# A change to a kernel

A Trainium2 kernel in raw Bass. Each change is traced through the code before it is run; then its result is given, and at the end why.

## The inputs

From the reference program:

~~~python
D_MODEL = 1024
BATCH = 1
SEQ = 512
DEPTH = 2
GRID_W = 64
CTX_LEN = 256
N_MIXERS = 2
N_FNET_LAYERS = (DEPTH + 1) // 2
N_RWKV_LAYERS = DEPTH // 2
N_VRES_LAYERS = N_RWKV_LAYERS - 1
FNET_GROUPS = 4
FNET_GROUP_DIM = D_MODEL // FNET_GROUPS
HEAD_SIZE = 64
N_HEADS = D_MODEL // HEAD_SIZE
D_DECAY_LORA = 64
D_AAA_LORA = 64
D_MV_LORA = 32
D_GATE_LORA = 128
N_DIRS = 2
N_EXPERTS = 16
D_EXPERT = 1024
CAPACITY_FACTOR = 2
NORM_EPS = 1e-6
LNX_EPS = 64e-5
CHUNK = 128
D_MIX = D_MODEL
GMLP_HEADS = 4
GMLP_HEAD_DIM = 64
GMLP_W = GMLP_HEADS * GMLP_HEAD_DIM
SSD_HEADS = 6
SSD_HEAD_DIM = 64
SSD_W = SSD_HEADS * SSD_HEAD_DIM
SSD_GROUPS = 2
SSD_STATE = 64
SSD_CONV = 4
SSD_XBC = SSD_W + 2 * SSD_GROUPS * SSD_STATE
MLA_HEADS = 6
MLA_NOPE = 64
MLA_ROPE = 32
MLA_V = 64
MLA_W = MLA_HEADS * MLA_V
MLA_Q_RANK = 384
MLA_KV_RANK = 256
ROPE_BASE = 10000.0
D_FF = 4 * D_MODEL
EPS = 1e-6
IN_WIDTHS = (2 * GMLP_W, SSD_W, SSD_XBC, SSD_HEADS, MLA_Q_RANK, MLA_KV_RANK, MLA_ROPE)
def setup_inputs(seed=0):
    out = dict(first_inputs(seed))
    for name, value in second_inputs(seed + 1).items():
        if name != "x":
            out[name + "_2"] = value
    return out
def setup_inputs(seed=0):
    import zlib
    import numpy as np
    out = dict(_drawn_inputs(seed))
    spreads = {}
    factors = {'ada_b': 3.055,
     'fnet_bo': 8.0,
     'rw_w1': 3.51,
     'rw_w2': 3.481,
     'rw_lnx_b': 8.0,
     'gmlp_v_norm_g_2': 8.0,
     'gmlp_b_s_2': 8.0,
     'ssd_conv_b_2': 2.832,
     'ssd_norm_g_2': 4.084,
     'mla_q_norm_g_2': 8.0,
     'mla_kv_norm_g_2': 8.0,
     'final_norm_g_2': 2.816}
    for name, (base, spread) in spreads.items():
        noise = np.random.default_rng([zlib.crc32(name.encode()), seed]).standard_normal(out[name].shape)
        drawn = base * np.exp(spread * noise) if base else spread * noise
        out[name] = __import__('jax').numpy.asarray(drawn.astype(out[name].dtype))
    for name, factor in factors.items():
        out[name] = (out[name] * factor).astype(out[name].dtype)
    return out
~~~

## The kernel

This version passes the check below. Parts that the changes do not touch are left out, as marked.

~~~python
import math
from contextlib import ExitStack
import numpy as np
import concourse.bass as bass
from concourse import mybir
F32 = mybir.dt.float32
F32R = mybir.dt.float32r
ALU = mybir.AluOpType
ACT = mybir.ActivationFunctionType
AX = mybir.AxisListType.X
P = 128
D = 1024
KT = D // P
TX, TC = 512, 256
TA = TX + TC
SEGS = ((0, TX), (TX, TC))
XSEG = ((0, TX),)
NE = 16
CAPX, CAPC = 2 * TX // NE, 2 * TC // NE
SLOT = 2048
NSLOT = 8
CH = 64
NCHX, NCHC = TX // CH, TC // CH
NCH = NCHX + NCHC
LEVELS = 6
STREAMS = ("kk", "kka0", "kka1", "kd0", "kd1", "lw0", "lw1", "v", "r", "g")
VEC_PARTS = {}
STOP = None
def vec_layout():
    off, at = 0, {}
# ... lines 31 to 35 left out
        at[name] = off
        off += n
    return at, off
VEC, NVEC = vec_layout()
def weight_plan(a):
    plan = []
    def cols(name, src, width=256):
# ... lines 43 to 103 left out
def build(nc, a, out, table):
    marks = {}
    ctx = ExitStack()
    with ctx:
        def sb(name, shape):
            return ctx.enter_context(nc.sbuf_tensor(name, shape, F32))
        def semaphore(name):
# ... lines 111 to 115 left out
        X, X_r = both("X", [P, KT, TA])
        H, H_r = both("H", [P, KT, TA])
        ring, ring_r = both("ring", [P, NSLOT, SLOT])
        vec = sb("vec", [P, NVEC])
        ident = sb("ident", [P, P])
        ones = sb("ones", [P, P])
        bones = sb("bones", [P, P])
        id64 = sb("id64", [P, 64])
        iota = sb("iota", [P, 64])
# ... lines 125 to 131 left out
        ps = ctx.enter_context(nc.psum_tensor("ps", [P, 8, 512], F32))
        dram = {s: nc.dram_tensor(f"st_{s}", (P, KT, TA), F32).ap() for s in STREAMS}
# ... lines 134 to 144 left out
        sems = {
            "T": semaphore("tensor_done"), "V": semaphore("vector_done"),
            "A": semaphore("scalar_done"), "G": semaphore("pool_done"),
            "const": semaphore("constants_loaded"), "out": semaphore("output_stored"),
        }
        for i in range(NSLOT):
            sems[f"slot{i}"] = semaphore(f"weight_slot_{i}_loaded")
        for i in range(5):
            sems[f"st{i}"] = semaphore(f"stage_tile_{i}_stored_by_pool")
            sems[f"sa{i}"] = semaphore(f"stage_tile_{i}_stored_by_scalar")
        for i in range(2):
            sems[f"ld{i}"] = semaphore(f"chunk_buffer_{i}_loaded")
        sems["aux"] = semaphore("stage_constants_loaded")
        tensor_done, vector_done, scalar_done, pool_done = (sems[e] for e in "TVAG")
        inputs_in, constants_in, output_out = sems["const"], sems["aux"], sems["out"]
        count = dict.fromkeys(sems, 0)
        waited = {}
        def did(e, ins, name=None, by=1):
            count[e] += by
            if name is not None:
                assert name not in marks, name
                marks[name] = (e, count[e])
        def at(step):
            e, v = table.get(step, ("T", 1)) if not table else table[step]
            return sems[e], v
        def later(eng, step):
            e, v = table.get(step, ("T", 1)) if not table else table[step]
            fresh = waited.get((eng.engine, e), 0) < v
            if fresh:
                waited[eng.engine, e] = v
            return fresh
        def own(eng, e):
            waited[eng.engine, e] = count[e]
            return sems[e], count[e]
        def phase(eng, e, name):
            marks[f"ph.{name}.{e}"] = (e, count[e])
            for other in "TVAG":
                if other != e and table and table[f"ph.{name}.{other}"][1] > 0:
                    if later(eng, f"ph.{name}.{other}"):
                        eng.wait_ge(*at(f"ph.{name}.{other}"))
        owner = [None] * 8
        nbank = [0]
        def bank(pe, key):
            b = nbank[0] % 8
            nbank[0] += 1
# ... lines 190 to 195 stand in the diff
        def tile(eng, key):
            if later(eng, key):
                eng.wait_ge(*at(key))
            return ps[:, table["bank." + key][1] if table else 0, :]
        plan = weight_plan(a)
        place = {name: (i % NSLOT, src.shape if src is not None else None) for i, (name, src) in enumerate(plan)}
        def weight(pe, name, of=ring):
            if later(pe, "w." + name):
                pe.wait_ge(*at("w." + name))
            s, (rows, cols) = place[name]
# ... lines 206 to 239 stand in the diff
        NEXT = {"moe0": "n1", "post": "m1", "moe1": "fg", "wout0": "n30", "mlp0": "n21", "wout1": "n31", "mlp1": "end"}
        EARLY = list(NEXT.values()) if STOP is None else list(NEXT.values())[:-1]
        def residual_scalar(act, tag, segs, norm, tiles=range(KT)):
            w = sum(s[1] for s in segs)
            for m in tiles if norm in EARLY else ():
                if later(act, f"{tag}.x{m}"):
                    act.wait_ge(*at(f"{tag}.x{m}"))
                did(A_, act.activation(H[:, m, 0:w], X[:, m, 0:w], ACT.Square).then_inc(scalar_done, 1), f"{norm}.sq{m}")
        def norm_sum(dve, norm, k, w):
# ... lines 249 to 252 left out
            did(V, dve.tensor_tensor(H[:, 0, 0:w], H[:, 0, 0:w], H[:, k, 0:w], ALU.add).then_inc(vector_done, 1))
# ... lines 254 to 256 left out
        def norm_scalar(act, tag, segs, n, shift):
            w = sum(s[1] for s in segs)
            rs = small_rs
            for k in range(KT) if tag not in EARLY else ():
                did(A_, act.activation(H[:, k, 0:w], X[:, k, 0:w], ACT.Square).then_inc(scalar_done, 1), f"{tag}.sq{k}")
# ... lines 262 to 264 left out
            if shift:
                for k in range(KT):
                    if later(act, f"{tag}.g{k}"):
                        act.wait_ge(*at(f"{tag}.g{k}"))
                    for i, (s0, sn) in enumerate(segs):
# ... lines 270 to 272 left out
        def norm_tensor(pe, tag, segs):
            if later(pe, f"{tag}.sum"):
                pe.wait_ge(*at(f"{tag}.sum"))
            for s0, sn in segs:
                b = bank(pe, f"{tag}.ss{s0}")
                did(T_, pe.matmul(b[:, 0:sn], ones[:, :], H[:, 0, s0:s0 + sn], start=True, stop=True).then_inc(tensor_done, 1), f"{tag}.ss{s0}")
        def norm_vector(dve, tag, segs, gain, shift):
# ... lines 280 to 283 left out
            for step in [f"free.{tag}.ss{s0}" for s0, _ in segs]:
                if later(dve, step):
                    dve.wait_ge(*at(step))
# ... lines 287 to 324 left out
        def ada_vector(dve, i):
# ... lines 326 to 335 left out
            for n in range(2):
                sc = ada[:, 24 * n + 8:24 * n + 16, :]
                g = vec[:, VEC["norm_g"] + 16 * i + 8 * n:VEC["norm_g"] + 16 * i + 8 * n + 8]
                did(V, dve.scalar_tensor_tensor(gsc[:, n, :, :], sc, 1.0,
                                                g.unsqueeze(2).to_broadcast([P, KT, 2]), ALU.add, ALU.mult).then_inc(vector_done, 1), f"gsc{i}.{n}")
            dve.wait_ge(*own(dve, V))
        def part(dve, i, n):
            t = tile(dve, f"ada{i}.{n}")
            o = VEC["ada_b"] + 48 * i + 12 * n
            did(V, dve.tensor_tensor(ada[:, 12 * n:12 * n + 12, :], t[:, 0:24].rearrange("p (m c) -> p m c", c=2),
                                     vec[:, o:o + 12].unsqueeze(2).to_broadcast([P, 12, 2]), ALU.add).then_inc(vector_done, 1), f"free.ada{i}.{n}")
# ... lines 347 to 451 left out
        def experts_tensor(pe, i, gather, spread):
# ... lines 453 to 495 left out
            for e in range(NE):
                xs = XS((e // 4) % 2)
                def first(nm):
# ... lines 499 to 824 left out
        def rw_vector(dve):
# ... lines 826 to 872 left out
            for m in range(KT):
# ... lines 874 to 883 left out
                else:
                    if later(dve, "s.lw1.4"):
                        dve.wait_ge(*at("s.lw1.4"))
                    if later(dve, "s.lw1.5"):
                        dve.wait_ge(*at("s.lw1.5"))
                    if later(dve, "s.lw1.6"):
                        dve.wait_ge(*at("s.lw1.6"))
                    if later(dve, "s.lw1.7"):
                        dve.wait_ge(*at("s.lw1.7"))
# ... lines 893 to 901 left out
                did(V, dve.scalar_tensor_tensor(ST[0], KS[m % 2], col("kk", m), RN, ALU.mult, ALU.mult).then_inc(vector_done, 1))
# ... lines 903 to 910 left out
        def rw_scalar(act):
            def store_decay(n):
# ... lines 913 to 915 left out
                did(f"sa{n % 4}", act.dma_start(*stored(f"lw{d}", m, n % 4, TA)).then_inc(sems[f"sa{n % 4}"], 16), f"s.lw{d}.{m}", by=16)
            def store_keys(m):
                if later(act, f"kout.{m}"):
                    act.wait_ge(*at(f"kout.{m}"))
                for s, stream in enumerate(("kk", "kka0", "kka1", "kd0", "kd1")):
                    did(f"sa{s}", act.dma_start(*stored(stream, m, s, TA)).then_inc(sems[f"sa{s}"], 16), f"s.{stream}.{m}", by=16)
# ... lines 922 to 940 left out
            for m in range(KT):
# ... lines 942 to 944 left out
                for s0, sn in SEGS:
                    t = tile(act, f"k.{m}.{s0}")
                    did(A_, act.activation(KS[m % 2][:, s0:s0 + sn], t[:, 0:sn], ACT.Copy).then_inc(scalar_done, 1), f"free.k.{m}.{s0}")
                marks[f"ks.{m}"] = (A_, count[A_])
                act.wait_ge(*own(act, A_))
                if m:
                    for step in [f"kn.{m - 1}.{s0}" for s0, _ in SEGS]:
                        if later(act, step):
                            act.wait_ge(*at(step))
                did(A_, act.activation(SQ, KS[m % 2], ACT.Square, scale=col("kk", m)).then_inc(scalar_done, 1), f"ksq.{m}")
# ... lines 955 to 966 left out
            if later(act, f"s.kd1.{KT - 1}"):
                act.wait_ge(*at(f"s.kd1.{KT - 1}"))
            if later(act, f"s.kd0.{KT - 1}"):
                act.wait_ge(*at(f"s.kd0.{KT - 1}"))
            if later(act, f"s.kka1.{KT - 1}"):
                act.wait_ge(*at(f"s.kka1.{KT - 1}"))
            if later(act, f"s.kka0.{KT - 1}"):
                act.wait_ge(*at(f"s.kka0.{KT - 1}"))
            if later(act, f"s.kk.{KT - 1}"):
                act.wait_ge(*at(f"s.kk.{KT - 1}"))
            n = 0
            for tag in ("v", "r", "g"):
                if tag == "g":
                    lora("lg", 0, ACT.Sigmoid, XSEG)
                for m in range(KT):
# ... lines 982 to 985 left out
                    for s0, sn in SEGS if tag == "v" else XSEG:
                        t = tile(act, f"{tag}.{m}.{s0}")
                        did(A_, act.activation(ST[s][:, s0:s0 + sn], t[:, 0:sn], ACT.Copy).then_inc(scalar_done, 1), f"free.{tag}.{m}.{s0}")
                    marks[f"{tag}o.{m}"] = (A_, count[A_])
                    n += 1
        def rw_pool(pool):
            def store(stream, m, s, w, after):
                if later(pool, after):
                    pool.wait_ge(*at(after))
                did(f"st{s}", pool.dma_start(*stored(stream, m, s, w)).then_inc(sems[f"st{s}"], 16), f"s.{stream}.{m}", by=16)
# ... lines 996 to 1003 left out
            for s in range(4):
                pool.wait_ge(sems[f"st{s}"], count[f"st{s}"])
            for step in [f"s.{x}.{KT - 1}" for x in ("kk", "kka0", "kka1", "kd0", "kd1")]:
                if later(pool, step):
                    pool.wait_ge(*at(step))
        LD = H[:, :, :].rearrange("p k t -> p (k t)").rearrange("p (b s n) -> p b s n", b=2, s=6)
# ... lines 1010 to 1017 left out
        BK = [take_scr(KT, 2, CH) for _ in range(2)]
        AR = [[take_scr(KT, 2, CH) for _ in range(2)],
# ... lines 1020 to 1023 left out
        SC = [take_scr(NE, 128), held(0, 0, NE, 128)]
        NM4 = [take_scr(LEVELS * 8, CH), None]
        NM = [[NM4[0][:, 8 * l:8 * l + 8, :] for l in range(LEVELS)],
              [held(1 + l // 4, (l % 4) * 512, 8, CH) for l in range(LEVELS)]]
        XI, XT, GT, QB = ([take_scr(8, CH), held(3, 512 * n, 8, CH)] for n in range(4))
        BKT = [take_scr(NE, CH), held(2, 1024, NE, CH)]
        SV = [take_scr(NE, CH), held(4, 0, NE, CH)]
        ZS = [take_scr(8, CH) for _ in range(2)]
        MD = take_scr(2, 128)
        LM = take_scr(2, LEVELS * CH)
        RST = take_scr(512)
        PT = take_scr(4, 8)
        def units():
            for step in range(NCH):
                pair = []
                for d in range(2):
                    s = step - NCHC
                    if s < 0:
                        c = NCHX + (step if d == 0 else NCHC - 1 - step)
                    else:
                        c = s if d == 0 else NCHX - 1 - s
                    pair.append((2 * step + d, d, c, s >= 0, s < NCHX // 2))
                yield pair
        def rows(q):
            return slice(64 * q, 64 * q + 64)
        def odd(t, q):
            return t.rearrange("p (j q) c -> p j q c", q=2)[:, :, q, :]
        def pairs(t):
            return t[:, 0:256].rearrange("p (j c) -> p j c", c=CH)
        def chunk_streams(d, img):
# ... lines 1054 to 1084 stand in the diff
                    if later(act, f"til{u - 1}"):
                        act.wait_ge(*at(f"til{u - 1}"))
                if later(act, f"cs{u}"):
                    act.wait_ge(*at(f"cs{u}"))
                did(A_, act.activation(EM, EM, ACT.Exp).then_inc(scalar_done, 1))
                did(A_, act.activation(EN, CS, ACT.Exp, scale=-1.0).then_inc(scalar_done, 1))
                did(A_, act.activation(EP, CS, ACT.Exp).then_inc(scalar_done, 1), f"exps{u}")
            steps = list(units())
            did("sa0", act.dma_start(RST, a["rst"]).then_inc(sems["sa0"], 16), by=16)
            did("sa0", act.dma_start(MD[:, :, :], a["md"].rearrange("p (d c) -> p d c", d=2)).then_inc(sems["sa0"], 16), by=16)
            did("sa0", act.dma_start(LM[:, :, :], a["lm"].rearrange("p (d c) -> p d c", d=2)).then_inc(sems["sa0"], 16), "wkvc", by=16)
            for u, d, c, img, first in steps[0]:
                for n, s in chunk_streams(d, False):
                    did(f"sa{1 + d}", act.dma_start(LD[:, d, n, :].rearrange("p (k t) -> p k t", t=CH),
                                                dram[s][:, :, c * CH:c * CH + CH]).then_inc(sems[f"sa{1 + d}"], 16), by=16)
                marks[f"ld{u}"] = (f"sa{1 + d}", count[f"sa{1 + d}"])
            exps(*steps[0][0])
# ... lines 1102 to 1110 stand in the diff
                            t = tile(act, f"G{u}.{l}.{g}")
                            did(A_, act.activation(GT[d][:, 4 * g:4 * g + 4, :], pairs(t), ACT.Copy).then_inc(scalar_done, 1), f"free.G{u}.{l}.{g}")
                    if n + 1 < len(steps) and l >= 4:
                        exps(*steps[n + 1][l - 4])
                for u, d, c, img, first in pair:
                    for g in range(2):
                        t = tile(act, f"Q{u}.{g}")
                        did(A_, act.activation(QB[d][:, 4 * g:4 * g + 4, :], pairs(t), ACT.Copy).then_inc(scalar_done, 1), f"free.Q{u}.{g}")
                for u, d, c, img, first in pair:
                    for g in range(2):
                        t = pairs(tile(act, f"S{u}.{g}"))
                        for q in range(2):
                            did(A_, act.activation(odd(SV[d][rows(1 - q), 8 * g:8 * g + 8, :], q), t[rows(1 - q)], ACT.Copy).then_inc(scalar_done, 1))
                        marks[f"free.S{u}.{g}"] = (A_, count[A_])
        def wkv_vector(dve):
            did(V, dve.memset(ZS[0][:, :, :], 0.0).then_inc(vector_done, 1))
            did(V, dve.memset(ZS[1][:, :, :], 0.0).then_inc(vector_done, 1), "z0")
# ... lines 1128 to 1130 left out
            def v3(t):
                return t.rearrange("p (j t) -> p j t", t=CH)
            def flat(t):
                return t.rearrange("p j t -> p (j t)")
            def scan(u, d, c, img, first):
                if later(dve, f"ld{u}"):
                    dve.wait_ge(*at(f"ld{u}"))
                ld = LD[:, d]
                cs, lw = (CS, ld[:, 4, :]) if d == 0 else (CS[:, ::-1], ld[:, 4, ::-1])
                did(V, dve.tensor_tensor_scan(cs, RST, lw, 0.0, ALU.mult, ALU.add).then_inc(vector_done, 1))
                dve.wait_ge(*own(dve, V))
                did(V, dve.tensor_tensor(EM, CS, ld[:, 4, :], ALU.subtract).then_inc(vector_done, 1), f"cs{u}")
            def tildes(u, d, c, img, first):
                ld = LD[:, d]
# ... lines 1145 to 1150 left out
                did(V, dve.scalar_tensor_tensor(r[:, :, 0, :], v3(ld[:, 2, :]), -1.0, v3(EM), ALU.mult, ALU.mult).then_inc(vector_done, 1))
                if img:
                    did(V, dve.tensor_tensor(r[:, :, 1, :], v3(ld[:, 5, :]), v3(EP), ALU.mult).then_inc(vector_done, 1))
                for q in range(2):
                    did(V, dve.tensor_tensor(b[rows(q), :, 1 - q, :], v3(ld[rows(q), 3, :]), v3(EN[rows(q)]), ALU.mult).then_inc(vector_done, 1))
                    did(V, dve.tensor_tensor(b[rows(q), :, q, :], v3(ld[rows(q), 0, :]), v3(EN[rows(q)]), ALU.mult).then_inc(vector_done, 1))
                e = CH - 1 if d == 0 else 0
                did(V, dve.tensor_copy(PT[:, u % 4, :], v3(EP)[:, :, e]).then_inc(vector_done, 1), f"til{u}")
            steps = list(units())
            for un in steps[0]:
                scan(*un)
                tildes(*un)
            idb = id64[:, :].unsqueeze(1).to_broadcast([P, 8, CH])
            for n, pair in enumerate(steps):
# ... lines 1165 to 1175 stand in the diff
                    did(V, dve.tensor_tensor(XI[d][:, :, :], NM[d][0], idb, ALU.add).then_inc(vector_done, 1), f"xi{u}.0.0")
                    marks[f"xi{u}.0.1"] = marks[f"xi{u}.0.0"]
# ... lines 1178 to 1189 stand in the diff
                            t = pairs(tile(dve, f"P{u}.{l}.{g}"))
                            x = XI[d][:, 4 * g:4 * g + 4, :]
                            did(V, dve.tensor_tensor(x, t, x, ALU.add).then_inc(vector_done, 1), f"xi{u}.{l}.{g}")
                            marks[f"free.P{u}.{l}.{g}"] = (V, count[V])
                        if l < LEVELS - 1:
                            dve.wait_ge(*own(dve, V))
                            for g in range(2):
                                did(V, dve.transpose(flat(XT[d][:, 4 * g:4 * g + 4, :]),
                                                     flat(XI[d][:, 4 * g:4 * g + 4, :])).then_inc(vector_done, 1), f"xt{u}.{l}.{g}")
                    if n + 1 < len(steps):
                        if l >= 4:
                            tildes(*steps[n + 1][l - 4])
                        if l in (3, 4):
                            scan(*steps[n + 1][l - 3])
                if img:
                    for u, d, c, img, first in pair:
                        for g in range(2):
                            t = pairs(tile(dve, f"Y{u}.{g}"))
                            y = YA[:, 4 * g:4 * g + 4, c * CH:c * CH + CH]
                            ins = dve.tensor_copy(y, t) if first else dve.tensor_tensor(y, t, y, ALU.add)
                            did(V, ins.then_inc(vector_done, 1), f"free.Y{u}.{g}")
                for u, d, c, img, first in pair:
                    for g in range(2):
                        t = pairs(tile(dve, f"Z{u}.{g}"))
                        z = ZS[d][:, 4 * g:4 * g + 4, :]
                        did(V, dve.tensor_tensor(z, t, z, ALU.add).then_inc(vector_done, 1), f"free.Z{u}.{g}")
                dve.wait_ge(*own(dve, V))
                for u, d, c, img, first in pair:
                    z = ZS[d][:, :, :]
                    did(V, dve.tensor_tensor(z, z, PT[:, u % 4, :].unsqueeze(2).to_broadcast([P, 8, CH]), ALU.mult).then_inc(vector_done, 1), f"zn{u}")
        def wkv_tensor(pe):
            def each(g):
                return [(j, q, slice((j % 4) * CH, (j % 4) * CH + CH)) for j in range(4 * g, 4 * g + 4) for q in range(2)]
            for pair in units():
                for u, d, c, img, first in pair:
                    bk, ar = BK[d], AR[(u // 2) % 2][d]
                    if later(pe, f"til{u}"):
                        pe.wait_ge(*at(f"til{u}"))
# ... lines 1228 to 1230 left out
                    for g in range(2):
                        for q in range(2):
# ... lines 1233 to 1236 left out
                            did(T_, ins.then_inc(tensor_done, 1), f"A{u}.{2 * g + q}")
# ... lines 1238 to 1250 left out
                for l in range(1, LEVELS):
                    for u, d, c, img, first in pair:
                        if later(pe, f"nm{u}.{l}"):
                            pe.wait_ge(*at(f"nm{u}.{l}"))
                        for g in range(2):
# ... lines 1256 to 1258 left out
                            for j, q, o in each(g):
                                ins = pe.matmul(b[rows(q), o], NM[d][l][rows(q), j, :], XT[d][rows(q), j, :],
                                                start=True, stop=True)
                            did(T_, ins.then_inc(tensor_done, 1), f"G{u}.{l}.{g}")
                    for u, d, c, img, first in pair:
                        for g in range(2):
# ... lines 1265 to 1267 left out
                            if later(pe, f"xi{u}.{l - 1}.{g}"):
                                pe.wait_ge(*at(f"xi{u}.{l - 1}.{g}"))
                            for j, q, o in each(g):
                                ins = pe.matmul(b[rows(q), o], GT[d][rows(q), j, :], XI[d][rows(q), j, :],
                                                start=True, stop=True)
                            did(T_, ins.then_inc(tensor_done, 1), f"P{u}.{l}.{g}")
                for u, d, c, img, first in pair:
                    ar = AR[(u // 2) % 2][d]
                    if later(pe, f"free.V{u}.0"):
                        pe.wait_ge(*at(f"free.V{u}.0"))
                    if later(pe, f"free.V{u}.1"):
                        pe.wait_ge(*at(f"free.V{u}.1"))
                    for step in [f"zn{u - 2}"] if u >= 2 else []:
                        if later(pe, step):
                            pe.wait_ge(*at(step))
                    for g in range(2):
# ... lines 1284 to 1290 stand in the diff
                    for g in range(2):
                        b = bank(pe, f"S{u}.{g}")
                        if later(pe, f"free.Q{u}.{g}"):
                            pe.wait_ge(*at(f"free.Q{u}.{g}"))
                        if later(pe, f"xi{u}.{LEVELS - 1}.{g}"):
                            pe.wait_ge(*at(f"xi{u}.{LEVELS - 1}.{g}"))
                        for j, q, o in each(g):
                            ins = pe.matmul(b[rows(q), o], XI[d][rows(q), j, :], QB[d][rows(q), j, :], start=True, stop=True)
                        did(T_, ins.then_inc(tensor_done, 1), f"S{u}.{g}")
                if img:
                    for u, d, c, img, first in pair:
                        ar = AR[(u // 2) % 2][d]
                        for g in range(2):
                            b = bank(pe, f"Y{u}.{g}")
                            if later(pe, f"free.S{u}.{g}"):
# ... lines 1306 to 1311 stand in the diff
                for u, d, c, img, first in pair:
                    for g in range(2):
                        b = bank(pe, f"Z{u}.{g}")
                        if later(pe, f"free.S{u}.{g}"):
                            pe.wait_ge(*at(f"free.S{u}.{g}"))
                        if later(pe, f"free.T{u}.1"):
                            pe.wait_ge(*at(f"free.T{u}.1"))
                        for j, q, o in each(g):
                            ins = pe.matmul(b[rows(q), o], BKT[d][:, 2 * j + q, :], SV[d][:, 2 * j + q, :],
                                            start=True, stop=True)
                        did(T_, ins.then_inc(tensor_done, 1), f"Z{u}.{g}")
            for n in range(5):
                marks[f"wf.hold.{n}"] = (T_, count[T_])
        PL = [S(4096 + 2560 * b, 5, 512) for b in range(4)]
        PW = [[S(14336 + 2560 * b + 512 * n, 512) for n in range(5)] for b in range(2)]
        def post_pool(pool):
            for m in range(KT):
# ... lines 1329 to 1335 left out
                did(G_, pool.tensor_tensor(YC, YC, BV, ALU.add).then_inc(pool_done, 1))
                pool.wait_ge(*own(pool, G_))
                did(G_, pool.tensor_tensor(YA[:, m, :], YC, PL[m % 4][:, 4, :], ALU.mult).then_inc(pool_done, 1), f"yo.{m}")
# ... lines 1339 to 1374 left out
        def post_scalar(act):
            def loads(m):
                for n, s in enumerate(("r", "kd0", "kd1", "v", "g")):
                    did(f"sa{m % 4}", act.dma_start(PL[m % 4][:, n, :], dram[s][:, m, 0:TX]).then_inc(sems[f"sa{m % 4}"], 16), by=16)
                marks[f"pl.{m}"] = (f"sa{m % 4}", count[f"sa{m % 4}"])
# ... lines 1380 to 1410 left out
        def post_tensor(pe):
            def one(key, src, after=None):
# ... lines 1413 to 1416 left out
                did(T_, pe.matmul(b, bones[:, :], src, start=True, stop=True).then_inc(tensor_done, 1), key)
# ... lines 1418 to 1424 left out
            linear_tensor(pe, "wo", "wo", lambda k, s0, sn: YA[:, k, s0:s0 + sn], XSEG, lambda k: f"yo.{k}")
# ... lines 1426 to 1442 left out
        def mla_pool(pool, l):
            did("aux", pool.dma_start(TR[HR, :, :], a["rope"].rearrange("p (s t) -> p s t", s=2)).then_inc(constants_in, 16), by=16)
            did("aux", pool.dma_start(NEG, a["neg"]).then_inc(constants_in, 16), f"mlac{l}", by=16)
# ... lines 1446 to 1887 left out
        def ssd_vector(dve, l):
# ... lines 1889 to 1960 left out
            for c in range(4):
# ... lines 1962 to 1965 left out
                for g in range(2):
                    dd = DEC[rows(g), 1, 6 * c + 3 * g:6 * c + 3 * g + 3].unsqueeze(2).to_broadcast([64, 3, 64])
                    did(V, dve.tensor_tensor(STT_[rows(g), :].rearrange("p (h c) -> p h c", c=64),
                                             HS[rows(g), c, :].rearrange("p (h c) -> p h c", c=64), dd, ALU.mult).then_inc(vector_done, 1))
# ... lines 1970 to 1973 left out
            for m in range(3):
# ... lines 1975 to 1977 left out
                for q in range(2):
                    if later(dve, f"{t0}ea{2 * m + q}"):
                        dve.wait_ge(*at(f"{t0}ea{2 * m + q}"))
                    did(V, dve.tensor_tensor(MIX[rows(q), 2 + m, :], to[rows(q), :], ABS[rows(q), 2 * m + q, :], ALU.mult).then_inc(vector_done, 1))
# ... lines 1982 to 2062 left out
        def mlp_scalar(act, l):
            t0 = f"i{l}."
            slots = mlp_slots(l)
            def high_weights(j):
# ... lines 2067 to 2069 left out
                if j >= 2:
                    if later(act, "wf." + slots[j - 2][4]):
                        act.wait_ge(*at("wf." + slots[j - 2][4]))
                did(A_, act.activation(WHI[j % 2], ring[:, place[name][0], :], ACT.Copy).then_inc(scalar_done, 1), f"wh.{name}")
            high_weights(0)
            for k in range(KT):
                did(A_, act.activation(HHI[:, k, :], H[:, k, 0:TX], ACT.Copy).then_inc(scalar_done, 1), f"{t0}hh{k}")
            high_weights(1)
            for j, (half, kind, i, n, name) in enumerate(slots):
                if kind == 1:
# ... lines 2080 to 2085 left out
                    for f in (16 * half + 2 * i, 16 * half + 2 * i + 1):
                        if later(act, f"{t0}rl{f}"):
                            act.wait_ge(*at(f"{t0}rl{f}"))
                        if half and f == 16:
                            if later(act, f"wf.{slots[15][4]}"):
                                act.wait_ge(*at(f"wf.{slots[15][4]}"))
                        did(A_, act.activation(HBH[:, f % 16, :], RL[:, f % 2, :], ACT.Copy).then_inc(scalar_done, 1), f"{t0}hbh{f}")
# ... lines 2093 to 2096 left out
        def mlp_vector(dve, l):
            t0 = f"i{l}."
            slots = mlp_slots(l)
            def low_weights(j):
# ... lines 2101 to 2104 left out
                did(V, dve.tensor_tensor(ring_r[:, at_slot, :], ring[:, at_slot, :], WHI[j % 2].bitcast(F32), ALU.subtract).then_inc(vector_done, 1), f"ws.{name}")
            low_weights(0)
            for k in range(KT):
                if later(dve, f"{t0}hh{k}"):
                    dve.wait_ge(*at(f"{t0}hh{k}"))
                did(V, dve.tensor_tensor(H_r[:, k, 0:TX], H[:, k, 0:TX], HHI[:, k, :].bitcast(F32), ALU.subtract).then_inc(vector_done, 1), f"{t0}hl{k}")
            low_weights(1)
            for j, (half, kind, i, n, name) in enumerate(slots):
# ... lines 2113 to 2127 left out
        def stages():
            names = ["ada0", "n0", "fnet", "m0", "moe0", "ada1", "n1", "rw", "wkv", "post", "m1", "moe1", "fg"]
            for l in range(2):
                names += [f"n2{l}", f"mla{l}", f"gmlp{l}", f"ssd{l}", f"wout{l}", f"n3{l}", f"mlp{l}"]
            names = names[:names.index(STOP) + 1] if STOP else names
            return names + ["end"]
        def vgain(name, i):
# ... lines 2135 to 2140 stand in the diff
                pe.wait_ge(*at("const"))
            for st in stages():
                if st in ("ada0", "ada1"):
                    ada_tensor(pe, int(st[3]))
                elif st in ("n0", "m0", "n1"):
                    norm_tensor(pe, st, SEGS)
                elif st == "m1" or st == "fg" or st[:2] in ("n2", "n3") or st == "end":
                    norm_tensor(pe, st, XSEG)
                elif st == "fnet":
                    fnet_tensor(pe)
                elif st[:3] == "moe":
                    moe_tensor(pe, int(st[3]))
                elif st == "rw":
                    rw_tensor(pe)
                elif st == "wkv":
                    wkv_tensor(pe)
                elif st == "post":
                    post_tensor(pe)
                elif st[:3] == "mla":
                    mla_tensor(pe, int(st[3]))
                elif st[:4] == "gmlp":
                    gmlp_tensor(pe, int(st[4]))
                elif st[:3] == "ssd":
                    ssd_tensor(pe, int(st[3]))
                elif st[:4] == "wout":
                    l = int(st[4])
                    linear_tensor(pe, f"wo{l}", f"i{l}.wout", lambda k, s0, sn: MIX[:, k, s0:s0 + sn], XSEG,
                                  lambda k: f"i{l}.mix")
                elif st[:3] == "mlp":
                    mlp_tensor(pe, int(st[3]))
                if st not in ("ada0", "ada1", "end"):
                    phase(pe, T_, st)
        @block.vector
        def _(dve):
# ... lines 2175 to 2179 left out
            if later(dve, "const"):
                dve.wait_ge(*at("const"))
            did(V, dve.tensor_scalar(small[:, 32:40], vec[:, VEC["ka"]:VEC["ka"] + 8], -1.0, 1.0, ALU.mult, ALU.add).then_inc(vector_done, 1))
            for st in stages():
# ... lines 2184 to 2189 left out
                elif st == "fg":
                    norm_vector(dve, st, XSEG, vgain("final_g", 0), False)
                    dve.wait_ge(*own(dve, V))
                    for k in range(KT):
                        did(V, dve.tensor_copy(X[:, k, 0:TX], H[:, k, 0:TX]).then_inc(vector_done, 1))
# ... lines 2195 to 2198 left out
                elif st == "end":
                    if STOP is None:
                        norm_vector(dve, st, XSEG, vgain("fin2", 0), False)
                    else:
# ... lines 2203 to 2207 left out
                        did(V, dve.tensor_copy(H[:, :, 0:TX], X[:, :, 0:TX]).then_inc(vector_done, 1))
# ... lines 2209 to 2233 left out
        def _(act):
            if later(act, "const"):
                act.wait_ge(*at("const"))
            if later(act, "eps"):
                act.wait_ge(*at("eps"))
            did(A_, act.activation(csil[:, :, 0:2], vec[:, VEC["c"]:VEC["c"] + 16].rearrange("p (k c) -> p k c", c=2),
                                   ACT.Silu).then_inc(scalar_done, 1), "csil")
            for st in stages():
                if st in ("n0", "m0", "n1"):
                    norm_scalar(act, st, SEGS, KT, (0,) if st[0] == "n" else (24,))
                elif st == "m1":
                    norm_scalar(act, st, XSEG, KT, (24,))
                elif st == "fg" or st[:2] in ("n2", "n3") or st == "end":
                    norm_scalar(act, st, XSEG, KT, None)
                elif st == "fnet":
                    fnet_scalar(act)
                elif st[:3] == "moe":
                    moe_scalar(act, int(st[3]))
                elif st == "rw":
                    rw_scalar(act)
                elif st == "wkv":
                    wkv_scalar(act)
                elif st == "post":
                    post_scalar(act)
                elif st[:3] == "mla":
                    mla_scalar(act, int(st[3]))
                elif st[:4] == "gmlp":
                    gmlp_scalar(act, int(st[4]))
                elif st[:3] == "ssd":
                    ssd_scalar(act, int(st[3]))
                elif st[:4] == "wout":
                    residual_scalar(act, f"wo{st[4]}", XSEG, NEXT[st])
                elif st[:3] == "mlp":
                    mlp_scalar(act, int(st[3]))
                if st not in ("ada0", "ada1", "end"):
                    phase(act, A_, st)
                    act.wait_ge(*own(act, A_))
        @block.gpsimd
        def _(pool):
            for st in stages():
                if st[:3] == "moe":
                    moe_pool(pool, int(st[3]))
                elif st == "rw":
                    rw_pool(pool)
                elif st == "wkv":
                    wkv_pool(pool)
                elif st == "post":
                    post_pool(pool)
                elif st[:3] == "mla":
                    mla_pool(pool, int(st[3]))
                elif st[:4] == "gmlp":
                    gmlp_pool(pool, int(st[4]))
                elif st[:3] == "ssd":
                    ssd_pool(pool, int(st[3]))
                if st not in ("ada0", "ada1", "end"):
                    phase(pool, G_, st)
                    if count[G_]:
                        pool.wait_ge(*own(pool, G_))
# ... lines 2292 to 2296 left out
def constants():
# ... lines 2298 to 2311 left out
    c["iota"] = np.tile(np.arange(64), (P, 1))
    e = np.arange(NE)[:, None, None]
    pair = 2 * np.arange(8)[None, :, None] + (i // 64)[None, None]
# ... lines 2315 to 2339 left out
def layout(x):
# ... lines 2341 to 2354 left out
    vecs = np.zeros((P, NVEC), np.float32)
# ... lines 2356 to 2375 left out
def kernel(**inputs):
# ... lines 2377 to 2379 left out
    table = {}
    for _ in range(2):
        nc = bacc.Bacc("TRN2", target_bir_lowering=False, num_devices=1)
        aps = {k: nc.dram_tensor(f"in_{k}", v.shape, mybir.dt.from_np(v.dtype), kind="ExternalInput").ap()
               for k, v in arrays.items()}
        out = nc.dram_tensor("outT", (D, TX), F32, kind="ExternalOutput").ap()
        table = build(nc, aps, out, table)
    r = run_bass_kernel_spmd(nc, [{f"in_{k}": v for k, v in arrays.items()}], core_ids=[0])
    return np.ascontiguousarray(r.results[0]["outT"].T)[None]
~~~

## The check

Each version is built for the chip and then run in the instruction-level simulator with its race detector on. The run must end, and the outputs must be finite and agree with the reference within bounds. A version can fail by a data race, a semaphore race, a deadlock, NaN or inf, wrong values, a read of memory that it has not written, or a refusal by the build. The simulator fills memory that was never written with NaN and refuses most reads of bytes that still belong to an earlier tile. The race detector takes semaphore waits and drains, with what follows from them, as order. Queue order serves between TensorE's matmuls and transposes, except in the row-tile case below; on another engine it does not order a compute instruction's write after an earlier compute instruction's read, whatever the distance. It also counts as data races, when nothing orders them, two engines on one PSUM bank and 32-partition quadrant, reads included; two matmuls from different row tiles of one tiling mode into one bank and quadrant; and two Pool instructions in which different Q7 cores both read or both write the same 16 partitions, the cores being counted from each operand's start partition. A wait on an engine's compute instruction covers its earlier compute instructions. Most reads of SBUF or PSUM bytes last written under another tensor's name are refused, padding included.

## Change 1, to the kernel above

~~~diff
--- before.py
+++ after.py
@@ -190,6 +190,8 @@
             if owner[b] is not None:
                 if later(pe, "free." + owner[b]):
                     pe.wait_ge(*at("free." + owner[b]))
+                if "also." + owner[b] in table and later(pe, "also." + owner[b]):
+                    pe.wait_ge(*at("also." + owner[b]))
             owner[b] = key
             marks["bank." + key] = ("bank", b)
             return ps[:, b, :]
@@ -206,34 +208,24 @@
             n = max(1, rows // P)
             return of[0:min(P, rows), s, 0:n * cols].rearrange("p (k c) -> p k c", c=cols)
         block = ctx.enter_context(nc.Block())
-        @block.sync
-        def _(sp):
-            def load(dst, src, name):
-                did("const", sp.dma_start(dst, src).then_inc(inputs_in, 16), by=16)
-            load(vec[:, :], a["vecs"], "c")
-            load(ident[:, :], a["ident"], "c")
-            load(bones[:, :], a["bones"], "c")
-            load(id64[:, :], a["id64"], "c")
-            load(iota[:, :], a["iota"], "c")
-            load(X[:, :, 0:TX], a["xT"].rearrange("(k p) t -> p k t", p=P), "c")
-            load(X[:, :, TX:TA], a["ctxT"].rearrange("(k p) t -> p k t", p=P), "c")
-            marks["const"] = ("const", count["const"])
-            for i, (name, src) in enumerate(plan):
-                if STOP is not None and not table.get("wf." + name) and table:
-                    break
-                if src is None:
-                    continue
-                if i >= NSLOT:
-                    if later(sp, "wf." + plan[i - NSLOT][0]):
-                        sp.wait_ge(*at("wf." + plan[i - NSLOT][0]))
-                rows, cols = src.shape
-                n = max(1, rows // P)
-                dst = ring[0:min(P, rows), i % NSLOT, 0:n * cols].rearrange("p (k c) -> p k c", c=cols)
-                did(f"slot{i % NSLOT}", sp.dma_start(dst, src.rearrange("(k p) c -> p k c", p=min(P, rows))).then_inc(sems[f"slot{i % NSLOT}"], 16), "w." + name, by=16)
-            if later(sp, "final"):
-                sp.wait_ge(*at("final"))
-            did("out", sp.dma_start(out.rearrange("(k p) t -> p k t", p=P), H[:, :, 0:TX]).then_inc(output_out, 16), by=16)
-            sp.wait_ge(sems["out"], 16)
+        def wkv_loads(sp):
+            for step in [f"s.{x}.{KT - 1}" for x in ("kk", "kka0", "kka1", "kd0", "kd1")]:
+                if later(sp, step):
+                    sp.wait_ge(*at(step))
+            for m in range(4, KT):
+                for step in (f"s.lw1.{m}", f"s.v.{m}", f"s.r.{m}", f"s.g.{m}"):
+                    if later(sp, step):
+                        sp.wait_ge(*at(step))
+            for pair in list(units())[1:]:
+                for u, d, c, img, first in pair:
+                    if later(sp, f"til{u - 2}"):
+                        sp.wait_ge(*at(f"til{u - 2}"))
+                    if later(sp, f"V{u - 2}.1"):
+                        sp.wait_ge(*at(f"V{u - 2}.1"))
+                    for n, s in chunk_streams(d, img):
+                        did(f"ld{d}", sp.dma_start(LD[:, d, n, :].rearrange("p (k t) -> p k t", t=CH),
+                                                   dram[s][:, :, c * CH:c * CH + CH]).then_inc(sems[f"ld{d}"], 16), by=16)
+                    marks[f"ld{u}"] = (f"ld{d}", count[f"ld{d}"])
         V, A_, T_, G_ = "V", "A", "T", "G"
         def col(name, i):
             return vec[:, VEC[name] + i:VEC[name] + i + 1]
@@ -1054,31 +1046,21 @@
             names = [f"kd{d}", "v", "kk", f"kka{d}", f"lw{d}"] + (["r"] if img else [])
             return sorted(enumerate(names), key=lambda x: x[0] != 4)
         def wkv_pool(pool):
-            def loads(u, d, c, img, first):
-                if u >= 2:
-                    if later(pool, f"til{u - 2}"):
-                        pool.wait_ge(*at(f"til{u - 2}"))
-                    if later(pool, f"V{u - 2}.1"):
-                        pool.wait_ge(*at(f"V{u - 2}.1"))
-                for n, s in chunk_streams(d, img):
-                    did(f"ld{d}", pool.dma_start(LD[:, d, n, :].rearrange("p (k t) -> p k t", t=CH),
-                                                          dram[s][:, :, c * CH:c * CH + CH]).then_inc(sems[f"ld{d}"], 16), by=16)
-                marks[f"ld{u}"] = (f"ld{d}", count[f"ld{d}"])
             steps = list(units())
             if later(pool, "wkvc"):
                 pool.wait_ge(*at("wkvc"))
             for n, pair in enumerate(steps):
                 for l in range(LEVELS):
                     for u, d, c, img, first in pair:
-                        if later(pool, f"sc{u}.3"):
-                            pool.wait_ge(*at(f"sc{u}.3"))
-                        for q in range(2):
-                            did(G_, pool.tensor_tensor(
-                                NM[d][l][rows(1 - q)], odd(SC[d][rows(1 - q)], q)[:, :, 0:CH],
-                                LM[rows(1 - q), d, l * CH:l * CH + CH].unsqueeze(1).to_broadcast([64, 8, CH]), ALU.mult).then_inc(pool_done, 1))
-                        marks[f"nm{u}.{l}"] = (G_, count[G_])
-                    if n + 1 < len(steps) and l in (2, 3):
-                        loads(*steps[n + 1][l - 2])
+                        if later(pool, f"also.A{u}.3"):
+                            pool.wait_ge(*at(f"also.A{u}.3"))
+                        if n and later(pool, f"P{u - 2}.{LEVELS - 1}.1"):
+                            pool.wait_ge(*at(f"P{u - 2}.{LEVELS - 1}.1"))
+                        if l == 0 and n and later(pool, f"xi{u - 2}.0.0"):
+                            pool.wait_ge(*at(f"xi{u - 2}.0.0"))
+                        did(G_, pool.tensor_tensor(
+                            NM[d][l], odd(SC[d], 1)[:, :, 0:CH],
+                            LM[:, d, l * CH:l * CH + CH].unsqueeze(1).to_broadcast([P, 8, CH]), ALU.mult).then_inc(pool_done, 1), f"nm{u}.{l}")
         def wkv_scalar(act):
             def exps(u, d, c, img, first):
                 if u:
@@ -1102,9 +1084,23 @@
             exps(*steps[0][1])
             for n, pair in enumerate(steps):
                 for u, d, c, img, first in pair:
+                    for b4 in range(4):
+                        t = tile(act, f"A{u}.{b4}").rearrange("p (h c) -> p h c", c=128)
+                        g, q = divmod(b4, 2)
+                        if n and later(act, f"nm{u - 2}.{LEVELS - 1}"):
+                            act.wait_ge(*at(f"nm{u - 2}.{LEVELS - 1}"))
+                        did(A_, act.activation(odd(SC[d][rows(1 - q), 8 * g:8 * g + 8, :], 1)[:, :, 0:CH],
+                                               t[rows(1 - q), :, 0:CH], ACT.Copy).then_inc(scalar_done, 1), f"also.A{u}.{b4}")
+                for u, d, c, img, first in pair:
                     for q in range(2):
                         t = tile(act, f"T{u}.{q}")
                         did(A_, act.activation(odd(BKT[d], q), t.rearrange("p (h c) -> p h c", c=CH), ACT.Copy).then_inc(scalar_done, 1), f"free.T{u}.{q}")
+                for u, d, c, img, first in pair:
+                    for g in range(2):
+                        t = tile(act, f"V{u}.{g}")[0:64, :].rearrange("p (j q c) -> p j q c", q=2, c=CH)
+                        for q in range(2):
+                            did(A_, act.activation(odd(SV[d][rows(q), 8 * g:8 * g + 8, :], q), t[:, :, q, :], ACT.Copy).then_inc(scalar_done, 1))
+                        marks[f"free.V{u}.{g}"] = (A_, count[A_])
                 for l in range(1, LEVELS):
                     for u, d, c, img, first in pair:
                         for g in range(2):
@@ -1165,11 +1161,13 @@
                 for u, d, c, img, first in pair:
                     for b4 in range(4):
                         t = tile(dve, f"A{u}.{b4}").rearrange("p (h c) -> p h c", c=128)
-                        w = 128 if img else CH
                         g, q = divmod(b4, 2)
-                        did(V, dve.tensor_tensor(odd(SC[d][:, 8 * g:8 * g + 8, :], q)[:, :, 0:w], t[:, :, 0:w],
-                                                 MD[:, d, 0:w].unsqueeze(1).to_broadcast([P, 4, w]), ALU.mult).then_inc(vector_done, 1), f"sc{u}.{b4}")
-                        marks[f"free.A{u}.{b4}"] = (V, count[V])
+                        did(V, dve.tensor_tensor(odd(SC[d][rows(q), 8 * g:8 * g + 8, :], 0)[:, :, 0:CH], t[rows(q), :, 0:CH],
+                                                 MD[rows(q), d, 0:CH].unsqueeze(1).to_broadcast([64, 4, CH]), ALU.mult).then_inc(vector_done, 1))
+                        if img:
+                            did(V, dve.tensor_tensor(odd(SC[d][:, 8 * g:8 * g + 8, :], q)[:, :, CH:2 * CH], t[:, :, CH:2 * CH],
+                                                     MD[:, d, CH:2 * CH].unsqueeze(1).to_broadcast([P, 4, CH]), ALU.mult).then_inc(vector_done, 1))
+                        marks[f"free.A{u}.{b4}"] = marks[f"sc{u}.{b4}"] = (V, count[V])
                 for u, d, c, img, first in pair:
                     if later(dve, f"nm{u}.0"):
                         dve.wait_ge(*at(f"nm{u}.0"))
@@ -1178,12 +1176,6 @@
                     dve.wait_ge(*own(dve, V))
                     did(V, dve.transpose(flat(XT[d][:, :, :]), flat(XI[d][:, :, :])).then_inc(vector_done, 1), f"xt{u}.0.0")
                     marks[f"xt{u}.0.1"] = marks[f"xt{u}.0.0"]
-                for u, d, c, img, first in pair:
-                    for g in range(2):
-                        t = tile(dve, f"V{u}.{g}")[0:64, :].rearrange("p (j q c) -> p j q c", q=2, c=CH)
-                        for q in range(2):
-                            did(V, dve.tensor_copy(odd(SV[d][rows(q), 8 * g:8 * g + 8, :], q), t[:, :, q, :]).then_inc(vector_done, 1))
-                        marks[f"free.V{u}.{g}"] = (V, count[V])
                 for l in range(1, LEVELS):
                     for u, d, c, img, first in pair:
                         for g in range(2):
@@ -1284,7 +1276,7 @@
                         b = bank(pe, f"Q{u}.{g}")
                         for j, q, o in each(g):
                             pe.matmul(b[rows(1 - q), o], ar[rows(q), j, 0, :], ZS[d][rows(q), j, :], start=True, stop=False)
-                            ins = pe.matmul(b[rows(1 - q), o], SC[d][rows(q), 2 * j + q, 0:CH],
+                            ins = pe.matmul(b[rows(1 - q), o], SC[d][rows(q), 2 * j, 0:CH],
                                             SV[d][rows(q), 2 * j + q, :], start=False, stop=True)
                         did(T_, ins.then_inc(tensor_done, 1), f"Q{u}.{g}")
                 for u, d, c, img, first in pair:
@@ -1306,6 +1298,7 @@
                                 pe.wait_ge(*at(f"free.S{u}.{g}"))
                             for j, q, o in each(g):
                                 pe.matmul(b[rows(q), o], ZS[d][rows(q), j, :], ar[rows(q), j, 1, :], start=True, stop=False)
+                            for j, q, o in each(g):
                                 ins = pe.matmul(b[rows(q), o], SV[d][:, 2 * j + q, :], SC[d][:, 2 * j + q, CH:2 * CH],
                                                 start=False, stop=True)
                             did(T_, ins.then_inc(tensor_done, 1), f"Y{u}.{g}")
@@ -2135,6 +2128,36 @@
             return lambda s, k: col(name, 8 * i + k)
         def again(n):
             return lambda s, k: gsc[:, n, k, s:s + 1]
+        @block.sync
+        def _(sp):
+            def load(dst, src, name):
+                did("const", sp.dma_start(dst, src).then_inc(inputs_in, 16), by=16)
+            load(vec[:, :], a["vecs"], "c")
+            load(ident[:, :], a["ident"], "c")
+            load(bones[:, :], a["bones"], "c")
+            load(id64[:, :], a["id64"], "c")
+            load(iota[:, :], a["iota"], "c")
+            load(X[:, :, 0:TX], a["xT"].rearrange("(k p) t -> p k t", p=P), "c")
+            load(X[:, :, TX:TA], a["ctxT"].rearrange("(k p) t -> p k t", p=P), "c")
+            marks["const"] = ("const", count["const"])
+            for i, (name, src) in enumerate(plan):
+                if STOP is not None and not table.get("wf." + name) and table:
+                    break
+                if src is None:
+                    continue
+                if name == "wo.0":
+                    wkv_loads(sp)
+                if i >= NSLOT:
+                    if later(sp, "wf." + plan[i - NSLOT][0]):
+                        sp.wait_ge(*at("wf." + plan[i - NSLOT][0]))
+                rows, cols = src.shape
+                n = max(1, rows // P)
+                dst = ring[0:min(P, rows), i % NSLOT, 0:n * cols].rearrange("p (k c) -> p k c", c=cols)
+                did(f"slot{i % NSLOT}", sp.dma_start(dst, src.rearrange("(k p) c -> p k c", p=min(P, rows))).then_inc(sems[f"slot{i % NSLOT}"], 16), "w." + name, by=16)
+            if later(sp, "final"):
+                sp.wait_ge(*at("final"))
+            did("out", sp.dma_start(out.rearrange("(k p) t -> p k t", p=P), H[:, :, 0:TX]).then_inc(output_out, 16), by=16)
+            sp.wait_ge(sems["out"], 16)
         @block.tensor
         def _(pe):
             if later(pe, "const"):
~~~

### Trace

1. The hunks, in order.
- `bank`: TensorE also waits on `"also." + owner[b]` before reusing a PSUM bank.
- The sync block moves down; new `wkv_loads(sp)` issues the `LD` chunk loads on `ld0`/`ld1` after waits on the `s.*` store marks, `til{u-2}` and `V{u-2}.1`.
- `wkv_pool`: `loads` removed; one 128-partition `tensor_tensor` writes `NM[d][l]` from `odd(SC[d], 1)[:, :, 0:CH]`; waits on `also.A{u}.3`, `P{u-2}.5.1`, `xi{u-2}.0.0` replace `sc{u}.3`.
- `wkv_scalar`: new copies from bank `A{u}.{b4}`, partitions `rows(1-q)`, columns `0:CH`, into the odd slots of `SC`, marked `also.A{u}.{b4}`; the `V{u}.{g}` copies into `SV` arrive here.
- `wkv_vector`: the `A` evacuation splits into `rows(q)`, `0:CH` into the even slots and, `if img`, all partitions, `CH:2*CH`.
- `wkv_vector`: the `V` copies are removed.
- `Q` matmul: stationary operand becomes `SC[d][rows(q), 2 * j, 0:CH]`.
- `Y` matmuls: one loop becomes two, all `start=True` first, then all `start=False`.
- The sync block reappears, calling `wkv_loads` at `name == "wo.0"`.

2. Bank `A{u}.{b4}` now has two readers. Both call `tile(eng, f"A{u}.{b4}")`, which waits only for TensorE's mark `A{u}.{2*g+q}`. ScalarE reads `t[rows(1 - q), :, 0:CH]`; VectorE first reads `t[rows(q), :, 0:CH]`. For b4=0 (q=0): ScalarE partitions 64-127, VectorE 0-63. For b4=1: the reverse. These two reads lie in different quadrants, so they alone do not collide.

3. The second VectorE read, `t[:, :, CH:2 * CH]` under `if img`, covers partitions 0-127. From `units()`: NCHC=4, NCHX=8, NCH=12; `s = step - 4`; img is `s >= 0`. Steps 0-3 (u=0..7) have img false and only the disjoint reads of step 2 occur. Step 4 gives u=8 (d=0, c=0) and u=9 (d=1, c=7), img true. On `A8.0` VectorE reads quadrants 0-3, columns 64-127 of each 128-wide head, while ScalarE reads quadrants 2-3, columns 0-63, of the same bank. The Trainium skill, page "PSUM — Partial Sum Buffer", states that two engines on one bank and quadrant collide even when both read and the columns differ. The check counts this as a data race.

4. Does any wait order the two reads? ScalarE's waits before `also.A8.0` are the `A8.0` mark and `nm6.5`. Pool's `nm6.5` follows `also.A6.3`, `P4.5.1` and `xi4.0.0`, all from earlier steps. ScalarE's earlier `exps` wait on `til` and `cs`, which VectorE issues inside step 3, before `sc8.0`. So ScalarE knows nothing of VectorE's step-4 reads.

5. The other direction. The VectorE loop is printed whole in the hunk: `tile(dve, ...)`, two `tensor_tensor`, the mark. It has no wait on `also.A`. VectorE's next wait is `nm8.0`, which does follow `also.A8.3`, but it comes after all eight `A` evacuations of the pair. TensorE's `A8.0` precedes both readers and cannot carry an order between them. The new wait in `bank` orders TensorE's next write after both readers; it does not order the readers. Finding: an unordered ScalarE/VectorE pair on one bank and quadrant, first at u=8, b4=0, then on every `A` bank through u=23.

6. Earlier places: ScalarE's writes into `SC`. ScalarE writes odd slots, columns `0:CH`, partitions `rows(1-q)` for b4=2g+q, so both halves are filled over q=0,1. The earlier reader is Pool's `nm{u-2}.5`, which ScalarE waits on. VectorE writes even slots `0:CH` and slots of parity q `CH:2*CH`, so the bytes are disjoint. Pool's read waits on `also.A{u}.3`, which covers the three earlier ScalarE copies. The `Q` matmul reads slot `2*j`, `rows(q)`: VectorE wrote local heads of bank 2g+q at slots 8g+2jj, which is 2j for j=4g+jj. TensorE waits on `xi{u}.{l-1}.{g}`, later VectorE marks that cover `sc`. Indices agree.

7. Pool's single instruction: `NM`, `SC` and `LM` all start at partition 0 with 128 partitions, so each Q7 core keeps its own 16. Rewriting `NM[d][l]` for u=2: the wait `P0.5.1` follows the `G0.l` matmuls that read it, and `xi0.0.0` covers VectorE's read of `NM[d][0]`. All operands are in SBUF.

8. The `V` copies on ScalarE. They read `[0:64]` of bank `V{u}.{g}`; ScalarE is now its only reader. They write `SV` at `rows(q)`, slot parity q. Earlier readers are `Y{u-2}` and `Z{u-2}`; the TensorE mark `V{u}.{g}` comes later in TensorE's stream than those, which covers them if the marks lie in lines 1238-1250, which are left out. The `S` copies write `rows(1-q)` of the same parity, disjoint. TensorE keeps its waits on `free.V{u}.0/1`.

9. `wkv_loads`. u=2: waits `til0` and `V0.1`, then five DMAs, `ld0` reaches 80; u=4 brings 160; u=8 adds six, 240+96=336. Each group issues after `til{u-2}`, which follows VectorE's wait on `ld{u-2}`, so one group per semaphore is in flight and the wait value is its full count. The store side waits on `s.x.7` for five streams and `lw1`, `v`, `r`, `g` for m=4..7. Which semaphores `lw0` and the m<4 stores use is in lines left out. `til0` also follows the `rw` phase waits, where Pool waited on `st0..3`. No deadlock shows: the printed `wkv_tensor` calls no `weight`, so the sync queue blocking before `wo.0` starves nothing printed.

10. The `Y` split, only `if img`. Order for g=0: (j0,q0), (j0,q1), (j1,q0) … (j3,q1), all `start=True`. The same PSUM page states that a first matmul clears the written-bits over the whole bank for the quadrants it writes. (j3,q0) therefore clears the bits of columns 0-191 on partitions 0-63. The second loop's `start=False` matmuls overwrite there for j=0,1,2 and accumulate only for j=3. On a chip the `ZS·ar` term is lost for three of four heads, which gives wrong values in `YA` from u=8. Whether the builder refuses this is not shown.

11. Ranking. Steps 6-9 close for u=0..7 on the printed lines. The bank conflict of steps 3-5 has no ordering wait on any schedule and is met at the start of step 4, on `A8.0`. The lost accumulation of step 10 arises later in the same step. The forecast is a data race on the `A` PSUM banks between ScalarE's new copy and VectorE's `if img` read.

Verdict before the run: it fails with a data race (chance of passing: 3 in 100).

### Result

The version failed with a data race.

~~~text
PsumBankConflict: PSUM bank conflict (core 0): Activation READ(ps) and the earlier DVE READ(ps) both use PSUM bank 3, partitions 64-95, and nothing orders them: the earlier instruction is DVE instruction #846 and engine Activation is only synchronized with DVE instructions through #831.
Prior Instruction I-21538 : DVE TensorTensor out=[dt.float32@scr_set+10304:[[22900, 128], [256, 4], [1, 64]]] in=[dt.float32@ps_set+1600:[[4096, 128], [128, 4], [1, 64]], dt.float32@scr_set+20544:[[22900, 128], [0, 4], [1, 64]]] op=AluOpType.mult  update:S[vector_done]++1
Current Instruction I-26096 : ACT Activation wait:S[pool_done]>=47 out=[dt.float32@scr_set+1475968:[[22900, 64], [256, 4], [1, 64]]] in=[dt.float32@ps_set+263680:[[4096, 64], [128, 4], [1, 64]], 0, 1, 0] func=ActivationFunctionType.Copy  update:S[scalar_done]++1
~~~

## Trying a fix

Steps 3 to 5 found it: bank 3, partitions 64-95, is `A8.0`; #846 is VectorE's `if img` read, and ScalarE's `pool_done>=47` matches `nm6.5`. VectorE must wait on `also.A{u}.{b4}` there. Step 10's `Y` split, which loses sums, is undone too.

~~~diff
--- before.py
+++ after.py
@@ -1166,4 +1166,6 @@
                                                  MD[rows(q), d, 0:CH].unsqueeze(1).to_broadcast([64, 4, CH]), ALU.mult).then_inc(vector_done, 1))
                         if img:
+                            if later(dve, f"also.A{u}.{b4}"):
+                                dve.wait_ge(*at(f"also.A{u}.{b4}"))
                             did(V, dve.tensor_tensor(odd(SC[d][:, 8 * g:8 * g + 8, :], q)[:, :, CH:2 * CH], t[:, :, CH:2 * CH],
                                                      MD[:, d, CH:2 * CH].unsqueeze(1).to_broadcast([P, 4, CH]), ALU.mult).then_inc(vector_done, 1))
@@ -1299,5 +1301,4 @@
                             for j, q, o in each(g):
                                 pe.matmul(b[rows(q), o], ZS[d][rows(q), j, :], ar[rows(q), j, 1, :], start=True, stop=False)
-                            for j, q, o in each(g):
                                 ins = pe.matmul(b[rows(q), o], SV[d][:, 2 * j + q, :], SC[d][:, 2 * j + q, CH:2 * CH],
                                                 start=False, stop=True)
~~~

VectorE's full-partition read now follows ScalarE's copy of the same bank; the narrower reads stay in separate quadrants. ScalarE's copy needs only TensorE's mark and earlier Pool work, so no cycle of waits appears. The `Y` matmuls return to the passing order, each sum closed before the next `start=True`. What remains is risk hidden in left-out lines: counts of `ld0` and `ld1`, and the mask that `LM` must now supply alone. Passing is likely. Chance of passing: 83 in 100.

The patched version passed the check.

The run confirms that one wait before VectorE's `if img` read removes the conflict, and the rest passes in the simulator; the patched version was not run on a chip. The patch cures the fault. It gives up that read's overlap with ScalarE's copy, and the two-loop `Y` order, whose fault no run tested alone. "needs only TensorE's mark and earlier Pool work" misses `exps`, earlier in ScalarE's queue, which waits on VectorE's earlier `til` and `cs`.

## Why change 1 failed

The deciding rule comes from the Trainium skill, page "PSUM — Partial Sum Buffer", and the message agrees: two engines may not use one bank and quadrant at once, even when both read and the columns are disjoint. Before the change VectorE was the one printed reader of the `A` banks.

On a chip, overlap raises `PSUM_COLLISION` and can return wrong data (not run).

For the `Y` split, the same page's rule on written-bits decides on a chip, as step 10 applies it.

The trace in hindsight. Steps 3 to 5 decided it, with the right pair and quadrants. Step 9's counts (80, 160, 240+96=336) recount correctly.

One clause of step 9 gives no order: "`til0` also follows the `rw` phase waits, where Pool waited on `st0..3`". `phase` waits on the count of `pool_done`, and Pool's waits on `st0..3` increment nothing. Steps 8 and 9 rested on left-out lines, so step 11's "Steps 6-9 close for u=0..7 on the printed lines" said too much; the patched version keeps the `V` copies and `wkv_loads`, which settles them for the simulator only. Step 8 also left `Q{u-2}` out of the earlier readers of `SV`; it precedes `Z{u-2}` in TensorE's stream, so the order argued there is unchanged.

Step 10's lost accumulation was not run to an output; the patched version restores the single loop. The failing version was built and simulated as far as the bank conflict, so the builder did not refuse the split, which closes that doubt.

To carry over. When the evacuation of a PSUM bank is split between ScalarE and VectorE, list the quadrants of every read, conditional ones included. Where two reads share a quadrant, look for waits, direct or through other engines, that order one read after the other; a wait by TensorE on both readers before it reuses the bank does not order them.
